# A change to a kernel

A Trainium2 kernel in Tile. Each change is traced through the code before it is run; then its result is given, and at the end why.

## The inputs

From the reference program:

~~~python
D_MODEL = 1024
BATCH = 1
SEQ = 1024
DEPTH = 1
N_MEM = 256
EPS = 1e-6
HEAD_DIM = 64
DIL_PATTERNS = ((128, 1), (512, 4), (2048, 16))
N_GROUPS = len(DIL_PATTERNS)
ATTN_SLOTS = 4
ATTN_HEADS = N_GROUPS * ATTN_SLOTS
ATTN_WIDTH = ATTN_HEADS * HEAD_DIM
ATTN_OUT = ATTN_SLOTS * HEAD_DIM
ROT_DIM = HEAD_DIM // 4
ROPE_THETA = 500000.0
CONV_WIDTH = 768
CONV_K = 3
MEM_HEADS = 4
MEM_HEAD_DIM = 128
MEM_WIDTH = MEM_HEADS * MEM_HEAD_DIM
N_BRANCH = 3
IN_SIZES = (ATTN_WIDTH, ATTN_WIDTH, ATTN_WIDTH, CONV_WIDTH, CONV_WIDTH, CONV_WIDTH,
            MEM_WIDTH, N_BRANCH * D_MODEL)
IN_COLS = sum(IN_SIZES)
IN_SPLITS = tuple(int(c) for c in np.cumsum(IN_SIZES)[:-1])
N_EXPERT_GROUPS = 4
EXPERTS_PER_GROUP = 8
N_EXPERTS = N_EXPERT_GROUPS * EXPERTS_PER_GROUP
TOP_K = 2
EXPERT_FF = 512
MOE_BLOCK = 256
kernel_name = 'hybrid_dilated_conv_mem_hmoe_block'
~~~

The reference program's inputs, by name, type and shape:

~~~text
x: float32 [1, 1024, 1024]
mem: float32 [1, 256, 1024]
positions: int32 [1, 1024]
g_mix: float32 [1, 1024]
g_mem: float32 [1, 1024]
w_in: float32 [1, 1024, 8192]
g_qn_attn: float32 [1, 64]
g_kn_attn: float32 [1, 64]
w_conv: float32 [1, 3, 768]
w_mem_kv: float32 [1, 1024, 1024]
g_qn_mem: float32 [1, 128]
g_kn_mem: float32 [1, 128]
w_proj_attn: float32 [1, 256, 1024]
w_proj_conv: float32 [1, 768, 1024]
w_proj_mem: float32 [1, 512, 1024]
w_out: float32 [1, 1024, 1024]
g_ffn: float32 [1, 1024]
w_router_group: float32 [1, 1024, 4]
b_router_group: float32 [1, 4]
w_router_expert: float32 [1, 1024, 32]
b_router_expert: float32 [1, 32]
w_gate: float32 [1, 32, 1024, 512]
w_up: float32 [1, 32, 1024, 512]
w_down: float32 [1, 32, 512, 1024]
~~~

## The kernel

This version passes the check below. Parts that the changes do not touch are left out, as marked.

~~~python
import math
from fractions import Fraction
from contextlib import ExitStack
import numpy as np
import concourse.bass as bass
import concourse.tile as tile
from concourse import mybir
from concourse.masks import make_identity
from concourse._compat import with_exitstack
F32 = mybir.dt.float32
F32R = mybir.dt.float32r
BF = mybir.dt.bfloat16
I32 = mybir.dt.int32
U32 = mybir.dt.uint32
AF = mybir.ActivationFunctionType
OP = mybir.AluOpType
AX = mybir.AxisListType
PSUM = bass.MemoryType.PSUM
DRAM = bass.MemoryType.DRAM
P = 128
S = 1024
D = 1024
NT = S // P
KT = D // P
EPS = 1e-6
NEG = -1e30
BIG = 1e6
HD = 64
# ... lines 29 to 35 left out
C_Q, C_K, C_V = 0, 768, 1536
# ... lines 37 to 39 left out
class WStream:
    def __init__(self, nc, raw, hl, raw_bufs, hl_bufs):
        self.nc, self.raw, self.hl = nc, raw, hl
# ... lines 43 to 45 left out
    def add(self, shape, loads):
        self.specs.append((shape, loads))
        return len(self.specs) - 1
    def _load(self):
# ... lines 50 to 52 left out
        t = self.raw.tile([P, 512], F32, name="wraw", tag="wraw")
# ... lines 54 to 60 left out
    def _split(self):
        i = self.n_split
        while self.n_raw <= i:
            self._load()
        r = self.raws.pop(i)
        n = r.shape[1]
        t = self.hl.tile([P, 2, 512], F32R, name="whl", tag="whl")
        self.nc.scalar.activation(t[:, 0, :n], r, AF.Copy)
# ... lines 69 to 71 left out
        while self.n_raw < min(len(self.specs), self.n_split + self.raw_bufs):
            self._load()
    def start(self):
        while self.n_raw < min(len(self.specs), self.raw_bufs):
            self._load()
    def get(self, i):
        while self.n_split <= i:
            assert self.n_split < self.n_done + self.hl_bufs
            self._split()
        return self.parts[i]
    def done(self, i):
        assert i == self.n_done
        self.n_done += 1
        self.parts.pop(i)
        self.pump()
    def pump(self, k=1):
        while k > 0 and self.n_split < min(len(self.specs), self.n_done + self.hl_bufs):
            self._split()
            k -= 1
class Emit:
# ... lines 92 to 95 left out
    def later(self, n, fn):
        self.q.append((self.t + n, len(self.q), fn))
    def _due(self, all_=False):
        while True:
            for k, (t, _, fn) in enumerate(self.q):
                if all_ or t <= self.t:
                    self.q.pop(k)
# ... lines 103 to 106 left out
    def unit(self, fn):
        fn()
        self.t += 1
        self._due()
        for h in self.hooks:
            h()
    def flush(self):
        while self.q:
# ... lines 115 to 117 left out
def tile_hybrid_block(ctx, tc, x, mem, positions, g_mix, g_mem, w_in, g_qn_attn, g_kn_attn,
# ... lines 119 to 134 left out
    m8 = ctx.enter_context(tc.tile_pool(name="m8", bufs=2))
# ... lines 136 to 140 left out
    hbuf = dram.tile([S, D], F32, name="hbuf")
    ybuf = dram.tile([2 * S, D], F32, name="ybuf")
    kv_d = dram.tile([P, 2 * D], F32, name="kv_d")
    E = Emit()
    def a8(name, dt=F32):
        return bigA.tile([P, 2, 1024], dt, name=name, tag="a8")
# ... lines 147 to 151 left out
        return tr.tile([P, 512], F32, name=name, tag="tr")
    def smb(name="smb"):
        return sm.tile([P, 512], F32, name=name, tag="sm")
    def st(shape, name, dt=F32, bufs=None):
# ... lines 156 to 161 stand in the diff
        y = st([P, n], f"rq_y{n}")
        nc.vector.tensor_scalar(y.bitcast(I32), a.bitcast(I32), -0.5, float(0x5F3759DF),
                                op0=OP.mult, op1=OP.add)
        t = st([P, n], f"rq_t{n}")
        for _ in range(3):
            nc.vector.scalar_tensor_tensor(t, y, -0.5, y, op0=OP.mult, op1=OP.mult)
            nc.vector.tensor_tensor(t, t, a, OP.mult)
            nc.vector.scalar_tensor_tensor(y, t, 1.5, y, op0=OP.add, op1=OP.mult)
        return y
    def mm3(ps, l, r, first, last):
        (lh, ll), (rh, rl) = l, r
        nc.tensor.matmul(ps, lhsT=lh, rhs=rh, start=first, stop=False)
        nc.tensor.matmul(ps, lhsT=lh, rhs=rl, start=False, stop=False)
        nc.tensor.matmul(ps, lhsT=ll, rhs=rh, start=False, stop=last)
    def split(hi, lo, src, g=None):
        if g is None:
            nc.scalar.activation(hi, src, AF.Copy)
            nc.vector.tensor_tensor(lo, src, hi.bitcast(F32), OP.subtract)
        else:
            nc.scalar.activation(hi, src, AF.Copy, scale=g)
# ... lines 182 to 188 left out
    wraw = dense.enter_context(tc.tile_pool(name="wrawp", bufs=5))
    whl = dense.enter_context(tc.tile_pool(name="whlp", bufs=8))
    ws = WStream(nc, wraw, whl, 5, 8)
    w_in_k = w_in.rearrange("(k p) c -> p k c", p=P)
# ... lines 193 to 205 stand in the diff
        for cb in range(4):
            gch = [blk(w_in_k, 2 * c, 2, C_GATE + b * 1024 + cb * 256, 256) for c in range(4)]
            pch = [blk(wpk, 2 * c, 2, cb * 256, 256) for c in range(nk // 2)]
            W["proj", b].append((gch, pch))
    def plan_conv():
        W["conv"] = []
        for j in range(6):
            W["conv"].append([ws.add([3, 128], [
                (0, 384, (3, 128),
                 w_in_k[:, kt, C_CONV:C_CONV + 2304].rearrange("p (s c) -> p s c", s=3)
                 [:, :, j * 128:(j + 1) * 128])]) for kt in range(KT)])
    def plan_wide(key, wk, c0):
# ... lines 218 to 226 stand in the diff
    W["proj0"] = [blk(w_pa_k, 0, 2, cb * 256, 256) for cb in range(4)]
    plan_conv()
    plan_proj(1, w_proj_conv, 6)
    plan_wide("qm", w_in_k, C_QM)
    plan_proj(2, w_proj_mem, 4)
    w_out_k = w_out.rearrange("(k p) c -> p k c", p=P)
    for h in range(2):
        plan_wide(("out", h), w_out_k, h * 512)
    MH = 128
    msc = MH ** -0.5
    hT = [r8.tile([P, 2, S], F32R, name=f"hT{k}", tag="r8") for k in range(6)]
# ... lines 238 to 251 stand in the diff
        nc.gpsimd.tensor_tensor(qn, qn, g_tile[:, None, :].to_broadcast([P, 4, MH]), OP.mult)
        return qn
    xt = [a8("xt") for _ in range(4)]
    xrow = [xt[i // 2][:, i % 2] for i in range(NT)]
# ... lines 256 to 261 left out
    at = ExitStack()
    atc = at.enter_context(tc.tile_pool(name="atc", bufs=1))
    atp = at.enter_context(tc.tile_pool(name="atp", bufs=2))
    t0s = ExitStack()
    t0 = t0s.enter_context(tc.tile_pool(name="t0", bufs=1))
    junk = t0.tile([P, D], BF, name="junk")
    def square(ss, i, r):
        nc.scalar.activation(junk, r, AF.Square, accum_out=ss[:, i:i + 1])
    ssx_ = [st([P, 4], "ssr4", bufs=2) for _ in range(2)]
    def x_square(half, i):
        square(ssx_[half], i, xrow[4 * half + i])
    def x_scale(half):
        y = rsqrt(ssx_[half], 4, 1.0 / D)
        for i in range(4):
            r = xrow[4 * half + i]
            if i % 2:
                nc.scalar.activation(r, r, AF.Copy, scale=y[:, i:i + 1])
# ... lines 279 to 288 left out
    def rope_tables():
        pi_ = t0.tile([P, NT], I32, name="posi")
# ... lines 291 to 295 left out
        for j in range(8):
            nc.gpsimd.tensor_scalar(ang[:, :, j], pf, float(inv[j]), None, op0=OP.mult)
        two_pi = Fraction(62831853071795864769252867665590057683943387987502, 10 ** 49)
        MAGIC = 1.5 * 2.0 ** 23
        def parts(unit, bits, n):
            c, rem = [], unit
            for _ in range(n):
                q = Fraction(2) ** (math.floor(math.log2(float(rem))) - bits + 1)
                v = int(rem / q) * q
                c.append(float(v))
# ... lines 306 to 312 left out
        def turns(n, a, unit):
            nc.gpsimd.tensor_scalar(n, a, float(1 / unit), MAGIC, op0=OP.mult, op1=OP.add)
# ... lines 315 to 334 left out
        def sines():
            nc.vector.tensor_scalar(tt, ang, -1.0, None, op0=OP.mult)
            nc.vector.tensor_tensor(tt, ang, tt, OP.max)
            hp = float(np.float32(math.pi / 2))
            nc.vector.tensor_scalar(tt, tt, -1.0, hp, op0=OP.mult, op1=OP.add)
            nc.vector.tensor_scalar(tt, tt, float(math.pi / 2 - hp), None, op0=OP.add)
# ... lines 341 to 348 left out
    mtmp = atc.tile([P, 256], F32, name="mtmp")
    par = atc.tile([P, 128], I32, name="par")
    gkm = atc.tile([P, MH], F32, name="gkm")
    zero = atc.tile([P, 256], F32, name="zero")
# ... lines 353 to 356 left out
    def att_consts():
        nc.gpsimd.iota(jp, pattern=[[1, 256]], base=0, channel_multiplier=-1,
                       allow_small_or_imprecise_dtypes=True)
        nc.vector.tensor_scalar(mtmp, jp, 0.0, None, op0=OP.is_ge)
        nc.vector.scalar_tensor_tensor(maskI, jp, 128.0, mtmp, op0=OP.is_le, op1=OP.mult)
        nc.vector.tensor_scalar(maskE[0:64], jp[0:64, :128], 0.0, None, op0=OP.is_ge)
        nc.vector.tensor_scalar(maskE[64:128], jp[64:128, :128], 0.0, None, op0=OP.is_le)
        nc.gpsimd.iota(par, pattern=[[1, 128]], base=128, channel_multiplier=-1)
        nc.vector.tensor_scalar(par, par, 1, None, op0=OP.bitwise_and)
        nc.vector.tensor_scalar(mask3, par, 0.0, None, op0=OP.is_equal)
        for m_ in (maskI, maskE, mask3):
            nc.vector.tensor_scalar(m_, m_, -1.0, -NEG, op0=OP.add, op1=OP.mult)
        nc.gpsimd.dma_start(gkm, bc_rows(g_kn_mem, MH))
# ... lines 370 to 375 stand in the diff
    qT, kT, vv, statg = {}, {}, {}, {}
    def qk_chain(g, t, ps):
        dil = DILS[g]
        sq = smb("sq")
        nc.scalar.activation(sq, ps, AF.Square)
        ss = st([P, 8], "ss8")
        nc.vector.tensor_reduce(ss, sq.rearrange("p (h d) -> p h d", d=HD), AX.X, OP.add)
        y = rsqrt(ss, 8, 1.0 / HD)
        qn = atp.tile([P, 8, HD], F32, name="qn", tag="qn", bufs=3)
        nc.vector.tensor_tensor(qn, ps.rearrange("p (h d) -> p h d", d=HD),
                                y[:, :, None].to_broadcast([P, 8, HD]), OP.mult)
        qv = qn.rearrange("p (s h) d -> p s h d", s=2)
        nc.gpsimd.tensor_tensor(qv, qv, gqk[:, :, None, :].to_broadcast([P, 2, 4, HD]), OP.mult)
        rot = qn[:, :, 0:ROT].rearrange("p h (s e) -> p h s e", s=2)
        rA = atp.tile([P, 8, 2, 8], F32, name="rA", tag="rA", bufs=1)
        rB = atp.tile([P, 8, 2, 8], F32, name="rB", tag="rB", bufs=1)
        for o_, c in ((rA, 0), (rB, 1)):
            for s in range(2):
                nc.gpsimd.tensor_tensor(o_[:, :, s], rot[:, :, s],
                                        cs[:, c, t][:, None, :].to_broadcast([P, 8, 8]), OP.mult)
# ... lines 396 to 401 stand in the diff
                nc.tensor.transpose(p[:, c * P:(c + 1) * P], qf[:, c * P:(c + 1) * P], ident)
            n = P // dil
            L = S // dil
            for c, dst in ((0, qT[g]), (1, kT[g])):
                for pr in range(2):
                    src = p[:, (2 * c + pr) * P:(2 * c + pr + 1) * P].rearrange(
                        "p (i r) -> p r i", r=dil)
                    d = dst[:, pr].rearrange("p (r i) -> p r i", r=dil)[:, :, t * n:(t + 1) * n]
                    if c == 0:
# ... lines 411 to 419 stand in the diff
                    ws.pump(2)
                    for kt in range(4):
                        x_piece(0, kt)
                        ws.pump(kt > 0)
                ps = bank()
                for kt in range(KT):
                    w = ws.get(W["qk", g][kt])
                    mm3(ps, hcols(kt, slice(t * P, (t + 1) * P)), (w[:, 0], w[:, 1]),
                        kt == 0, kt == KT - 1)
                    if t == NT - 1:
                        ws.done(W["qk", g][kt])
                    if (g, t) == (0, 0) and kt + 4 < KT:
                        x_piece(0, kt + 4)
                        x_square(1, kt)
                        ws.pump()
                    if g == 0 and t in (2, 3) and kt % 2:
                        x_piece(1, 4 * (t - 2) + kt // 2)
                if (g, t) == (0, 0):
                    x_scale(1)
                    sines()
                    nc.sync.dma_start(xm, mem.rearrange("(a p) d -> p a d", p=P))
                qk_chain(g, t, ps)
                ws.pump()
            return u
# ... lines 444 to 451 stand in the diff
                return h[:, T * P:(T + 1) * P]
            if dil == 4:
                return h.rearrange("p (i r) -> p r i", r=4)[:, T // 2, (T % 2) * P:(T % 2 + 1) * P]
# ... lines 455 to 460 stand in the diff
                    o = (kt % 2) * 256
                    mm3(ps, (vcols(kt, 0, T), vcols(kt, 1, T)),
                        (w[:, 0, o:o + 256], w[:, 1, o:o + 256]), kt == 0, kt == KT - 1)
                    if T == NT - 1 and kt % 2:
                        ws.done(W["v", g][kt // 2])
                nc.scalar.activation(v[:, T], ps, AF.Copy)
                ws.pump()
            return u
        return [unit(T) for T in range(NT)]
    memT, mrs = [], []
    def mem_rows(kp):
        if kp == 0:
            memT.extend([b8("memT", F32R), b8("memT", F32R)])
        p = trb()
        for b_ in range(2):
            for a in range(2):
                kt = 2 * kp + b_
                nc.tensor.transpose(p[:, (2 * b_ + a) * P:(2 * b_ + a + 1) * P],
                                    xm[:, a, kt * P:(kt + 1) * P], ident)
        for b_ in range(2):
            kt = 2 * kp + b_
            v_ = memT[kt // 4].rearrange("p s (k m) -> p s k m", k=4)
            split(v_[:, 0, kt % 4], v_[:, 1, kt % 4], p[:, b_ * 256:(b_ + 1) * 256],
                  gT[:, 1, kt:kt + 1])
        if kp == 3:
# ... lines 486 to 492 stand in the diff
            ps = bank()
            for kt in range(KT):
                w = ws.get(W[key][kt])
                v_ = memT[kt // 4].rearrange("p s (k m) -> p s k m", k=4)
                c = slice(m_ * P, (m_ + 1) * P)
                mm3(ps, (v_[:, 0, kt % 4, c], v_[:, 1, kt % 4, c]), (w[:, 0], w[:, 1]),
                    kt == 0, kt == KT - 1)
                if m_ == 1:
                    ws.done(W[key][kt])
            stg = atp.tile([P, 512], F32, name="stg", tag="stg", bufs=1)
            r = mrs[0][:, m_:m_ + 1]
            if key == "mv":
# ... lines 505 to 511 stand in the diff
                        nc.tensor.transpose(p[:, h * P:(h + 1) * P], qn[:, h], ident)
                    nc.vector.tensor_copy(stg, p)
# ... lines 514 to 520 stand in the diff
    for i in range(4):
        x_square(0, i)
    x_scale(0)
    def softmax_unit(ps, nh, nk, mask, qt, h0, g):
        pt = atp.tile([P, 512], F32, name="pt", tag="pt", bufs=3)
        sg = statg[g]
        for h in range(nh):
            c = slice(h * nk, (h + 1) * nk)
            nc.vector.tensor_tensor_reduce(out=pt[:, c], in0=ps[h], in1=mask, scale=1.0,
                                           scalar=-3e38, op0=OP.add, op1=OP.max,
                                           accum_out=sg[:, qt, 0, h0 + h:h0 + h + 1])
        nb = st([P, 4], "nb")
        nc.vector.tensor_scalar(nb[:, :nh], sg[:, qt, 0, h0:h0 + nh], -0.125, None, op0=OP.mult)
        for h in range(nh):
            c = slice(h * nk, (h + 1) * nk)
            nc.scalar.activation(pt[:, c], pt[:, c], AF.Exp, bias=nb[:, h:h + 1], scale=0.125,
                                 accum_out=sg[:, qt, 1, h0 + h:h0 + h + 1])
        return pt
    def pT_of(pt):
# ... lines 540 to 542 left out
        r = atp.tile([P, 512], F32, name="pTs", tag="pTs")
        nc.scalar.activation(r, p, AF.Copy)
        return r
    def att_units(g):
        dil = DILS[g]
        L = S // dil
        units = []
        q, k = qT[g], kT[g]
        v = vv[g].rearrange("p a (t c) -> p (a t) c", c=256)
# ... lines 552 to 557 left out
        def interior(r, i0, kt0, qt, pr):
            t0_ = r * L + i0
            def u():
                ps = [bank()[:, :256] for _ in range(2)]
                for h in range(2):
                    nc.tensor.matmul(ps[h],
                                     lhsT=sel(q, 2 * pr + h)[:, t0_:t0_ + P],
                                     rhs=sel(k, 2 * pr + h)[:, kt0 * P:kt0 * P + 256],
                                     start=True, stop=True)
                pt = softmax_unit(ps, 2, 256, maskI, qt, 2 * pr, g)
                def pv():
                    r_ = pT_of(pt)
                    def fin():
                        po = smb("po")
                        for h in range(2):
                            for kb in range(2):
                                c = (2 * h + kb) * P
                                nc.tensor.matmul(
                                    po[h * 64:(h + 1) * 64, :P],
                                    lhsT=v[:, kt0 + kb, (2 * pr + h) * 64:(2 * pr + h + 1) * 64],
                                    rhs=r_[:, c:c + P], start=(kb == 0), stop=(kb == 1))
                        nc.vector.tensor_copy(ov[:, pr, r, i0:i0 + P], po[:, :P])
                    E.later(1, fin)
                E.later(2, pv)
            units.append(u)
        def edge(r, kt_hi, kt_lo, qt):
            base = r * L
            def u():
                ps = four()
                for h in range(4):
                    for s, (i0, kt_) in enumerate(((L - 64, kt_hi), (0, kt_lo))):
                        nc.tensor.matmul(ps[h][s * 64:(s + 1) * 64],
                                         lhsT=sel(q, h)[:, base + i0:base + i0 + 64],
                                         rhs=sel(k, h)[:, kt_ * P:(kt_ + 1) * P],
                                         start=True, stop=True)
                pt = softmax_unit(ps, 4, P, maskE, qt, 0, g)
                def pv():
                    r_ = pT_of(pt)
                    def fin():
                        po = smb("po")
                        for h in range(4):
                            for s, kt_ in enumerate((kt_hi, kt_lo)):
                                c = (h // 2) * P + s * 64
                                nc.tensor.matmul(
                                    po[(h % 2) * 64:(h % 2 + 1) * 64, c:c + 64],
                                    lhsT=v[:, kt_, h * 64:(h + 1) * 64],
                                    rhs=r_[:, h * P + s * 64:h * P + s * 64 + 64],
                                    start=True, stop=True)
                        pv_ = po[:, :256].rearrange("p (a c) -> p a c", a=2)
                        nc.vector.tensor_copy(ov[:, :, r, L - 64:L], pv_[:, :, :64])
                        nc.vector.tensor_copy(ov[:, :, r, 0:64], pv_[:, :, 64:])
                    E.later(1, fin)
                E.later(2, pv)
            units.append(u)
        def diag(T):
            def u():
                ps = four()
                for h in range(4):
                    nc.tensor.matmul(ps[h],
                                     lhsT=sel(q, h)[:, T * P:(T + 1) * P],
                                     rhs=sel(k, h)[:, T * P:(T + 1) * P], start=True, stop=True)
                pt = softmax_unit(ps, 4, P, mask3, T, 0, g)
                def pv():
                    r_ = pT_of(pt)
                    def fin():
                        po = smb("po")
                        for h in range(4):
                            nc.tensor.matmul(
                                po[(h % 2) * 64:(h % 2 + 1) * 64, (h // 2) * P:(h // 2 + 1) * P],
                                lhsT=v[:, T, h * 64:(h + 1) * 64], rhs=r_[:, h * P:(h + 1) * P],
                                start=True, stop=True)
                        nc.vector.tensor_copy(ov[:, :, T, :],
                                              po[:, :256].rearrange("p (a i) -> p a i", a=2))
                    E.later(1, fin)
                E.later(2, pv)
            units.append(u)
# ... lines 634 to 646 left out
        return units
    def put_stats(g):
# ... lines 649 to 654 left out
            q_.dma_start(sd[0:64], sg[64:128, 7])
        elif g == 1:
            v = sd.rearrange("(i r) c -> i r c", r=4)
            q_.dma_start(v[64:192], sg[:, 0:4])
            q_.dma_start(v[192:256], sg[0:64, 4:8])
# ... lines 660 to 680 stand in the diff
        sn = ftp.tile([P, NT, 3, 2, 4], F32, name="sn")
        nc.gpsimd.dma_start(sn.rearrange("p t g a h -> p t (g a h)"),
                            stat_d.rearrange("(t p) g c -> p t (g c)", p=P))
        mx = ftp.tile([P, NT, 4], F32, name="mx")
# ... lines 685 to 690 left out
        mb = mx[:, :, None, :].to_broadcast([P, NT, 3, 4])
# ... lines 692 to 694 left out
        nc.scalar.activation(ee, ee, AF.Exp, scale=0.125)
# ... lines 696 to 701 left out
    def combine(ftp, ee, sel, oT1):
        fT = ftp.tile([12, S], F32, name="fT")
        for hf in range(2):
# ... lines 705 to 708 left out
            nc.scalar.activation(fT[:, hf * 512:(hf + 1) * 512], p[:12], AF.Copy)
        for pr in range(2):
            oT[pr] = b8("oT0", F32R) if pr == 0 else oT1
            for hf in range(2):
                def u(pr=pr, hf=hf):
                    o = slice(hf * 512, (hf + 1) * 512)
                    for g in range(3):
                        ps = bank()
                        nc.tensor.matmul(ps, lhsT=sel[:, 2 * g + pr].rearrange("p a c -> p (a c)"),
                                         rhs=fT[:, o], start=True, stop=True)
                        nc.vector.tensor_tensor(og[g][:, pr, o], og[g][:, pr, o], ps, OP.mult)
                        if g:
                            nc.gpsimd.tensor_tensor(og[0][:, pr, o], og[0][:, pr, o],
                                                    og[g][:, pr, o], OP.add)
                    split(oT[pr][:, 0, o], oT[pr][:, 1, o], og[0][:, pr, o])
                E.later(1 + 2 * pr + hf, u)
    merged = []
    def gate_steps(chunks, jj, o, last, cuts=()):
        pg = bank()
        for kt in range(KT):
            w = ws.get(chunks[kt // 2])
            c = (kt % 2) * 256 + jj * P
            mm3(pg, (w[:, 0, c:c + P], w[:, 1, c:c + P]), hcols(kt, o), kt == 0, kt == KT - 1)
            if last and kt % 2:
# ... lines 733 to 735 left out
        yield pg
    def gate_mm(*a):
        return next(gate_steps(*a))
    def proj_mm(chunks, nk, zT, jj, o, last):
        pp = bank()
        for kt in range(nk):
            w = ws.get(chunks[kt // 2])
            c = (kt % 2) * 256 + jj * P
            mm3(pp, (w[:, 0, c:c + P], w[:, 1, c:c + P]), (zT[kt][:, 0, o], zT[kt][:, 1, o]),
                kt == 0, kt == nk - 1)
            if last and kt % 2:
                ws.done(chunks[kt // 2])
# ... lines 748 to 759 stand in the diff
        def u():
            pp = proj_mm([W["proj0"][cb]], 2, oT, jj, o, last)
            m_ = merged[cb][:, jj, o]
            nc.vector.tensor_tensor(m_, pp, m_, OP.mult)
            ws.pump()
        E.unit(u)
    def project(b, nk, zT, tp_, mid=None, gates={}):
        for cb in range(4):
            gch, pch = W["proj", b][cb]
            for jj, hf, o, last in halves:
                def u(jj=jj, hf=hf, o=o, last=last, cb=cb, gch=gch, pch=pch):
                    pg = gates.pop((cb, jj, hf), None) or gate_mm(gch, jj, o, last)
                    sg = tp_.tile([P, 512], F32, name="sg", tag="sg")
                    nc.scalar.activation(sg, pg, AF.Sigmoid)
                    if mid and last and cb == 3:
                        mid()
                    pp = proj_mm(pch, nk, zT, jj, o, last)
                    m_ = merged[cb][:, jj, o]
                    nc.vector.tensor_tensor(sg, pp, sg, OP.mult)
                    nc.gpsimd.tensor_tensor(m_, m_, sg, OP.add)
# ... lines 780 to 788 stand in the diff
    with tc.tile_pool(name="oT1p", bufs=1) as o1p:
        oT1 = o1p.tile([P, 2, S], F32R, name="oT1")
        with tc.tile_pool(name="ftp", bufs=1) as ftp:
            ee, sel = group_weights(ftp)
            for g_ in gate_units[6:10]:
                E.unit(gate0(*g_))
            combine(ftp, ee, sel, oT1)
            for g_ in gate_units[10:]:
                E.unit(gate0(*g_))
            assert not E.q
        for g_ in gate_units:
            proj0(*g_)
    with tc.tile_pool(name="zp", bufs=1) as zp:
        zT = [b8(f"zT{j}", F32R) for j in range(4)]
        zT += [zp.tile([P, 2, S], F32R, name=f"zT{j}", tag=f"zT{j}") for j in range(4, 6)]
        with tc.tile_pool(name="cvp", bufs=1) as cv:
# ... lines 805 to 807 left out
            for j in range(6):
                cxs = {}
                def cpart(s, hf, j=j):
                    ps = bank()
                    o = slice(hf * 512, (hf + 1) * 512)
                    for kt in range(KT):
                        w = ws.get(W["conv"][j][kt])
# ... lines 815 to 817 left out
                        if s == 1 and hf == 1:
                            ws.done(W["conv"][j][kt])
                    if s == 0:
                        cxs[hf] = cv.tile([P, 512], F32, name="cx", tag="cx", bufs=2)
                        nc.scalar.activation(cxs[hf], ps, AF.Copy)
# ... lines 823 to 825 left out
                    else:
                        y = cv.tile([P, 512], F32, name="yc", tag="cx", bufs=2)
                        nc.scalar.activation(y, up[:, hf * 512:hf * 512 + 512], AF.Copy,
                                             scale=wc[:, j, 0:1])
# ... lines 830 to 836 left out
                for s in (0, 2, 1):
                    for hf in range(2):
                        E.unit(lambda s=s, hf=hf: cpart(s, hf))
        with tc.tile_pool(name="pjc", bufs=2) as pj:
# ... lines 841 to 845 left out
    kvs = mp.tile([P, 2 * D], F32, name="kvs")
    nc.gpsimd.dma_start(kvs, kv_d)
    kmT = kvs[:, 0:D].rearrange("p (h m) -> p h m", h=4)
    vm = kvs[:, D:2 * D].rearrange("p (k c) -> p k c", k=2)
    gqm = mp.tile([P, MH], F32, name="gqm")
    nc.gpsimd.dma_start(gqm, bc_rows(g_qn_mem, MH))
# ... lines 852 to 855 left out
    def mem_q(t):
        ps = bank()
        for kt in range(KT):
            w = ws.get(W["qm"][kt])
            mm3(ps, hcols(kt, slice(t * P, (t + 1) * P)), (w[:, 0], w[:, 1]), kt == 0, kt == KT - 1)
            if t == NT - 1:
                ws.done(W["qm"][kt])
# ... lines 863 to 866 left out
    def mem_qT(t):
        qn = mq.pop(t)
        p = trb()
        for h in range(4):
            nc.tensor.transpose(p[:, h * P:(h + 1) * P], qn[:, h], ident)
        qm = mpt.tile([P, 4, P], F32, name="qm", tag="qm", bufs=1)
        nc.scalar.activation(qm, p.rearrange("p (h m) -> p h m", h=4), AF.Copy)
        return qm
    def mem_s(t, qm):
        sps, nbs = [], []
        for hp in range(2):
# ... lines 878 to 881 left out
            nb = st([P, 2], "mnb")
            nc.vector.tensor_reduce(nb, ps.rearrange("p (h m) -> p h m", h=2), AX.X, OP.max)
            nc.vector.tensor_scalar(nb, nb, -msc, None, op0=OP.mult)
            sps.append(ps)
            nbs.append(nb)
        def softmax():
            dns = []
            for hp in range(2):
                pt = mpt.tile([P, 512], F32, name="mpP", tag="mpP", bufs=4)
                dn = st([P, 2], "mdn")
                for h in range(2):
                    c = slice(h * 256, (h + 1) * 256)
                    nc.scalar.activation(pt[:, c], sps[hp][:, c], AF.Exp, bias=nbs[hp][:, h:h + 1],
                                         scale=msc, accum_out=dn[:, h:h + 1])
                mP[t, hp] = pt
                dns.append(dn)
            for hp in range(2):
                nc.vector.reciprocal(dns[hp], dns[hp])
                pv_ = mP[t, hp].rearrange("p (h m) -> p h m", h=2)
                nc.gpsimd.tensor_tensor(pv_, pv_, dns[hp][:, :, None].to_broadcast([P, 2, 256]),
                                        OP.mult)
        return softmax
    def mem_pT(t, hp):
        pt = mP.pop((t, hp))
# ... lines 906 to 909 left out
        nc.scalar.activation(r_, p, AF.Copy)
# ... lines 911 to 924 left out
    def mem_fill(i):
        jj, hf, o, last = halves[i]
        for pg in gate_steps(W["proj", 2][0][0], jj, o, last, CUTS):
            yield
        mgates[0, jj, hf] = pg
    carry = []
    for t in range(NT + 3):
        def u(t=t):
            q = mem_q(t) if t < NT else mem_fill(t - NT)
            a, b = t - 2, t - 3
            next(q)
            qm = mem_qT(a) if 0 <= a < NT else None
            if carry:
                mem_pv(*carry.pop())
            if t == NT + 2:
                r_ = mem_pT(b, 0)
            next(q)
            soft = mem_s(a, qm) if qm is not None else None
            next(q)
            if 0 <= b and t < NT + 2:
                r_ = mem_pT(b, 0)
            if soft:
                soft()
            next(q)
            if b >= 0:
                mem_pv(b, 0, r_)
                carry.append((b, 1, mem_pT(b, 1)))
            for _ in q:
                pass
            if t < NT:
                mq[t] = head_norm(mpt, mq[t], gqm, 2)
            ws.pump()
        E.unit(u)
    mem_pv(*carry.pop())
    mps.close()
    def msplit(t):
        m_ = m8.tile([P, 2, KT, P], F32R, name="mt", tag="m8")
        for cb in range(4):
            c = slice(2 * cb, 2 * cb + 2)
            split(m_[:, 0, c], m_[:, 1, c], merged[cb][:, :, t * P:(t + 1) * P])
        return m_
# ... lines 966 to 977 left out
    xe = [post.tile([P, D], F32, name=f"xe{i}") for i in range(2)]
    wts = post.tile([P, 2, NT], F32, name="wts")
    pos = post.tile([P, NT, NE], F32, name="pos")
    toti = post.tile([P, 1], I32, name="toti")
    nx = post.tile([P, NE], F32, name="nx")
    idx = post.tile([P, NE], I32, name="idx")
    yrow = post.tile([P, NE], I32, name="yrow")
# ... lines 985 to 990 left out
    gffn = op_.tile([P, D], F32, name="gffn")
    def router_loads():
# ... lines 993 to 997 left out
        nc.gpsimd.dma_start(gffn, bc_rows(g_ffn, D))
    def router_consts():
        nc.gpsimd.tensor_tensor(wr, wr, gfT[:, :, None].to_broadcast([P, KT, 36]), OP.mult)
# ... lines 1001 to 1013 left out
        nc.gpsimd.tensor_copy(aux[:, :, 0], pcol.to_broadcast([P, NT]))
        nc.gpsimd.tensor_scalar(aux[:, :, 1], iot[:, :NT], -64.0, None, op0=OP.add)
        nc.gpsimd.tensor_scalar(prio, iot[:, 0:4], -1.0, 4.0, op0=OP.mult, op1=OP.add)
    E.later(4, router_loads)
    E.later(6, router_consts)
# ... lines 1019 to 1022 left out
    class XStream:
# ... lines 1024 to 1027 left out
        def add(self, kind, src):
            self.specs.append((kind, src))
# ... lines 1030 to 1034 left out
        def load(self, queue=nc.sync):
            kind, src = self.specs[self.n_raw]
            pool, tag = (r8, "r8") if kind == "gu" else (bigA, "a8")
# ... lines 1038 to 1041 left out
        def ahead(self):
            while self.n_raw < min(len(self.specs), self.n_rel + self.n_ahead):
                self.load()
        def piece(self, i):
            while self.n_raw <= i:
                self.load()
            return self.raws[i]
        def release(self, i):
            self.raws.pop(i)
            self.n_rel += 1
            self.ahead()
        def split(self, eng=None):
# ... lines 1054 to 1056 left out
            nc.scalar.activation(t[:, 0], src, AF.Copy)
# ... lines 1058 to 1062 left out
        def get(self, i):
            while self.n_split <= i:
                self.split()
            return self.parts[i]
        def done(self, i):
            assert i == self.n_done
            self.n_done += 1
            self.parts.pop(i)
            for _ in range(2):
# ... lines 1072 to 1090 left out
    class Routing:
        def __init__(self, pool):
            T = lambda name, sh, dt=F32: pool.tile(sh, dt, name=name)
# ... lines 1094 to 1101 left out
        def top2(self, a, b):
# ... lines 1103 to 1106 left out
            nc.vector.tensor_tensor(l_, l_, rsx[:, a:b, None].to_broadcast(bl), OP.mult)
            nc.vector.tensor_tensor(l_, l_, br[:, None, :].to_broadcast(bl), OP.add)
            nc.vector.tensor_reduce(gmx, l_[:, :, 0:4], AX.X, OP.max)
            nc.vector.tensor_tensor(oh, l_[:, :, 0:4], gmx[:, :, None].to_broadcast(b4), OP.is_ge)
            nc.vector.tensor_tensor(oh, oh, prio[:, None, :].to_broadcast(b4), OP.mult)
            gp = st([P, n], f"gp{n}", bufs=1)
            nc.vector.tensor_reduce(gp, oh, AX.X, OP.max)
            nc.vector.tensor_tensor(oh, oh, gp[:, :, None].to_broadcast(b4), OP.is_equal)
            nc.vector.tensor_scalar(oh, oh, -2.0 * NEG, NEG, op0=OP.mult, op1=OP.add)
            nc.vector.tensor_tensor(em, l_[:, :, 4:36].rearrange("p t (g e) -> p t g e", g=4),
                                    oh[:, :, :, None].to_broadcast(b48), OP.min)
# ... lines 1118 to 1124 left out
            for c in range(2):
                nc.vector.tensor_tensor(self.M[:, c, a:b], iot[:, None, :NE].to_broadcast([P, n, NE]),
                                        self.idf[:, a:b, c][:, :, None].to_broadcast([P, n, NE]),
                                        OP.is_equal)
            nc.vector.tensor_tensor(self.M[:, 0, a:b], self.M[:, 0, a:b], self.M[:, 1, a:b], OP.add)
        def ranks(self):
# ... lines 1131 to 1135 left out
            for i in range(NT - 1):
                nc.tensor.matmul(rk[:, i + 1:], lhsT=ones,
                                 rhs=M[:, 0, i][:, None, :].to_broadcast([P, NT - 1 - i, NE]),
# ... lines 1139 to 1141 left out
        def rest(self):
            T = lambda name, sh: st(sh, name, bufs=1)
# ... lines 1144 to 1148 left out
            nc.vector.tensor_tensor(gd, lg[:, :, 0:4], self.gmx[:, :, None].to_broadcast([P, NT, 4]),
                                    OP.subtract)
            nc.scalar.activation(self.ge, gd, AF.Exp)
            nc.vector.memset(nx, 0.0)
            for m_ in range(1, S // CAP):
                nc.vector.scalar_tensor_tensor(nx, pc[:, :NE], float(CAP * m_), nx, op0=OP.is_gt,
                                               op1=OP.add)
            tot = T("tot", [P, 1])
            nc.vector.tensor_reduce(tot, nx, AX.X, OP.add)
            nc.vector.tensor_copy(toti, tot)
            pg = T("pg", [P, NT])
            nc.vector.tensor_reduce(pg, self.ge, AX.X, OP.add)
            nc.vector.reciprocal(pg, pg)
            e2 = T("e2", [P, NT])
            nc.vector.tensor_tensor(e2, self.m8[:, :, 1], self.m8[:, :, 0], OP.subtract)
            nc.scalar.activation(e2, e2, AF.Exp)
# ... lines 1165 to 1167 left out
            nc.vector.tensor_tensor(wts[:, 0], pg, rs, OP.mult)
# ... lines 1169 to 1179 left out
    def slot_rows(pool, e, engs):
        RT[e] = []
        for i in range(NT):
            R = pool.tile([P, P], BF, name="R", tag="R", bufs=8)
            engs[i % len(engs)].tensor_scalar(R, iob, pos[:, i, e:e + 1], None, op0=OP.is_equal)
            RT[e].append(R)
    def pick_weight(w, c, flag):
        s2 = st([P, 2], "pw2", bufs=1)
        nc.vector.tensor_tensor(s2, c[:, 5:7], c[:, 7:9], OP.add)
        nc.vector.tensor_tensor(s2, s2, c[:, 3:5], OP.add)
        nf = st([P, 1], "pwn", bufs=1)
# ... lines 1191 to 1193 left out
    def slots(e):
# ... lines 1195 to 1197 left out
        for i, R in enumerate(RT.pop(e)):
            nc.tensor.matmul(v[:, :n], lhsT=R, rhs=aux[:, i, :n], start=False, stop=(i == NT - 1))
        es = slice(e, e + 1)
        c = st([P, 9], "slc", bufs=1)
        nc.vector.tensor_copy(c[:, :n], v[:, :n])
        nc.vector.scalar_tensor_tensor(idx[:, es], c[:, 1:2], float(P), c[:, 0:1], op0=OP.mult,
                                       op1=OP.add)
        t1 = st([P, 1], "sl1", bufs=1)
        t2 = st([P, 1], "sl2", bufs=1)
        nc.vector.scalar_tensor_tensor(t1, c[:, 1:2], float(P), c[:, 0:1], op0=OP.mult, op1=OP.add)
        nc.vector.tensor_tensor(t2, c[:, 2:3], iot[:, es], OP.not_equal)
        if e in LAST:
            rel = st([P, NT], "rel", bufs=2)
            nc.vector.tensor_scalar(rel, iot[:, :NT], -float(P), 1.0, op0=OP.mult, op1=OP.add)
            nc.vector.tensor_scalar(rel, rel, t1[:, 0:1], None, op0=OP.add)
            w = st([P, 1], "lw", bufs=2)
# ... lines 1214 to 1216 left out
        nc.vector.scalar_tensor_tensor(yrow[:, es], t2, float(S), t1, op0=OP.mult, op1=OP.add)
# ... lines 1218 to 1225 left out
    x1 = [b8("x1") for _ in range(4)]
    for i in range(4):
        nc.sync.dma_start(x1[i], x[2 * i * P:2 * (i + 1) * P].rearrange("(a p) d -> p a d", p=P))
    def scale_rows(t, y):
        h2 = H2.pop(t)
        nc.scalar.activation(h2, h2, AF.Copy, scale=y)
        nc.scalar.dma_start(hbuf[t * P:(t + 1) * P], h2)
    H2 = {}
    def tail(t, hf):
        xr = x1[t // 2][:, t % 2]
        o = slice(hf * 512, (hf + 1) * 512)
        last = late.get("tile")
        sq = smb("sq")
        nc.scalar.activation(sq, xr[:, o], AF.Square, accum_out=ssx[:, t, hf:hf + 1])
        if hf == 1:
            if t == NT - 1:
                H2[t] = m8.tile([P, 2, 1024], F32, name="late", tag="m8")[:, 0]
            elif t == NT - 2:
                H2[t] = last[:, 0]
            else:
                H2[t] = op_.tile([P, D], F32, name="h2", tag="h2", bufs=2)
            nc.gpsimd.tensor_tensor(H2[t], xr, gffn, OP.mult)
        def norm(t0_):
            n = t + 1 - t0_
            ss = st([P, n], f"ss{n}")
            nc.vector.tensor_tensor(ss, ssx[:, t0_:t + 1, 0], ssx[:, t0_:t + 1, 1], OP.add)
            y = rsqrt(ss, n, 1.0 / D)
            nc.vector.tensor_copy(rsx[:, t0_:t + 1], y)
            def scale():
                for i in range(n):
                    scale_rows(t0_ + i, y[:, i:i + 1])
            return scale
        def tp():
            if (hf, t) == (1, NT - 1):
                xT = last[:, 1, 0:512]
# ... lines 1261 to 1266 left out
            nc.scalar.activation(xT, p, AF.Copy)
# ... lines 1268 to 1277 left out
        return norm, tp
    route = Routing(post)
    late = {}
    for hf in range(2):
        for t in range(NT):
            def u(t=t, hf=hf):
# ... lines 1284 to 1286 left out
                m_ = mts.pop((hf, t))
                ps = bank()
                for kt in range(KT):
                    w = ws.get(W["out", hf][kt])
# ... lines 1291 to 1328 left out
    for _ in range(2):
# ... lines 1330 to 1340 left out
    for _ in range(XHL - 2):
# ... lines 1342 to 1354 left out
        ps = bank()
# ... lines 1356 to 1367 left out
        ps = proj_e(0, e, (lambda: actT_e(e - 1)) if e else None)
# ... lines 1369 to 1371 left out
        ps = proj_e(1, e)
# ... lines 1373 to 1385 left out
        ps = [bank(), bank()]
# ... lines 1387 to 1471 left out
    def overflow():
        ov = ExitStack()
        op_ = ov.enter_context(tc.tile_pool(name="ovf", bufs=1))
        T = lambda name, sh, dt=F32: op_.tile(sh, dt, name=name)
# ... lines 1476 to 1594 left out
def kernel(**inputs):
# ... lines 1596 to 1600 left out
    for name in _INS:
        a = np.ascontiguousarray(inputs[name])
        arrays[f"in_{name}_dram"] = a
        args.append(nc.dram_tensor(f"in_{name}_dram", a.shape, mybir.dt.from_np(a.dtype),
                                   kind="ExternalInput").ap())
    for i, (shape, dtype) in enumerate(_OUTS):
        dt = mybir.dt.from_np(np.dtype(dtype))
        args.append(nc.dram_tensor(f"out_{i}_dram", shape, dt, kind="ExternalOutput").ap())
# ... lines 1609 to 1612 left out
~~~

## The check

Each version is built for the chip and then run in the instruction-level simulator with its race detector on. The run must end, and the outputs must be finite and agree with the reference within bounds. A version can fail by a data race, a semaphore race, a deadlock, NaN or inf, wrong values, a read of memory that it has not written, or a refusal by the build. The simulator fills memory that was never written with NaN and refuses most reads of bytes that still belong to an earlier tile. Tile gives a tile its slot at its first write; tiles of one tag take their slots in the order in which the code first writes them, while other ready work may be reordered; a deadlock over slots is found when the kernel is built.

## Change 1, to the kernel above

~~~diff
--- before.py
+++ after.py
@@ -156,6 +156,17 @@
         return small.tile(shape, dt, name=name, tag=name, **({"bufs": bufs} if bufs else {}))
     def bc_rows(ap, n):
         return bass.AP(tensor=ap.tensor, offset=ap.offset, ap=[[0, P], [1, n]])
+    def rsqrt_pool(ss, n, inv_d):
+        a, y, t = (st([P, n], f"rp_{c}{n}", bufs=1) for c in "ayt")
+        nc.gpsimd.tensor_scalar(a, ss, inv_d, EPS, op0=OP.mult, op1=OP.add)
+        nc.gpsimd.tensor_scalar(y.bitcast(I32), a.bitcast(I32), -0.5, float(0x5F3759DF),
+                                op0=OP.mult, op1=OP.add)
+        for _ in range(3):
+            nc.gpsimd.tensor_tensor(t, y, y, OP.mult)
+            nc.gpsimd.tensor_tensor(t, t, a, OP.mult)
+            nc.gpsimd.tensor_scalar(t, t, -0.5, 1.5, op0=OP.mult, op1=OP.add)
+            nc.gpsimd.tensor_tensor(y, y, t, OP.mult)
+        return y
     def rsqrt(ss, n, inv_d):
         a = st([P, n], f"rq_a{n}")
         nc.vector.tensor_scalar(a, ss, inv_d, EPS, op0=OP.mult, op1=OP.add)
@@ -193,13 +204,12 @@
     def blk(wk, k0, nk, c0, ncol):
         return ws.add([nk, ncol], [(0, nk * ncol, (nk, ncol), wk[:, k0:k0 + nk, c0:c0 + ncol])])
     W = {}
-    def plan_qkv(g):
+    def plan_qk(g):
         W["qk", g] = []
         for kt in range(KT):
             W["qk", g].append(ws.add([2, 256], [
                 (0, 256, (256,), w_in_k[:, kt, C_Q + g * 256:C_Q + (g + 1) * 256]),
                 (256, 512, (256,), w_in_k[:, kt, C_K + g * 256:C_K + (g + 1) * 256])]))
-        W["v", g] = [blk(w_in_k, 2 * c, 2, C_V + g * 256, 256) for c in range(4)]
     def plan_proj(b, wp, nk):
         wpk = wp.rearrange("(k p) c -> p k c", p=P)
         W["proj", b] = []
@@ -218,9 +228,11 @@
         W[key] = [blk(wk, kt, 1, c0, 512) for kt in range(KT)]
     w_kv_k = w_mem_kv.rearrange("(k p) c -> p k c", p=P)
     for g in range(3):
-        plan_qkv(g)
-        if g < 2:
-            plan_wide("mk" if g == 0 else "mv", w_kv_k, g * 512)
+        plan_qk(g)
+        if g:
+            plan_wide(("mk", "mv")[g - 1], w_kv_k, (g - 1) * 512)
+        for v_ in ((0, 1), (2,), ())[g]:
+            W["v", v_] = [blk(w_in_k, 2 * c, 2, C_V + v_ * 256, 256) for c in range(4)]
     W["gate0"] = [[blk(w_in_k, 2 * c, 2, C_GATE + cb * 256, 256) for c in range(4)]
                   for cb in range(4)]
     w_pa_k = w_proj_attn.rearrange("(k p) c -> p k c", p=P)
@@ -238,14 +250,12 @@
     hT += [m8.tile([P, 2, S], F32R, name=f"hT{k}", tag="m8") for k in range(6, 8)]
     def hcols(kt, sl):
         return hT[kt][:, 0, sl], hT[kt][:, 1, sl]
-    def head_norm(pool, ps, g_tile, bufs, r=None):
+    def head_norm(pool, ps, g_tile, bufs):
         sq = smb("sq")
-        nc.scalar.activation(sq, ps, AF.Square, **({} if r is None else {"scale": r}))
+        nc.scalar.activation(sq, ps, AF.Square)
         ss = st([P, 4], "ss4")
         nc.vector.tensor_reduce(ss, sq.rearrange("p (h d) -> p h d", d=MH), AX.X, OP.add)
         y = rsqrt(ss, 4, 1.0 / MH)
-        if r is not None:
-            nc.vector.tensor_scalar(y, y, r, None, op0=OP.mult)
         qn = pool.tile([P, 4, MH], F32, name="mqn", tag="mqn", bufs=bufs)
         nc.vector.tensor_tensor(qn, ps.rearrange("p (h d) -> p h d", d=MH),
                                 y[:, :, None].to_broadcast([P, 4, MH]), OP.mult)
@@ -370,6 +380,7 @@
         for kk in range(3):
             nc.gpsimd.dma_start(wc[:, :, kk], w_conv[0, kk].rearrange("(j p) -> p j", p=P))
         nc.gpsimd.memset(zero, 0.0)
+        nc.scalar.activation(mtmp[:, 0:1], zero[:, 0:1], AF.Exp)
         for i in range(2 * S // P):
             nc.sync.dma_start(ybuf[i * P:(i + 1) * P].rearrange("p (a c) -> p a c", a=4),
                               zero[:, None, :].to_broadcast([P, 4, 256]))
@@ -396,6 +407,8 @@
         nc.gpsimd.tensor_tensor(rot[:, :, 0], rA[:, :, 0], rB[:, :, 1], OP.subtract)
         nc.gpsimd.tensor_tensor(rot[:, :, 1], rA[:, :, 1], rB[:, :, 0], OP.add)
         def tp():
+            if t == 0:
+                qT[g], kT[g] = a8("qT"), a8("kT")
             p = trb()
             qf = qn.rearrange("p h d -> p (h d)")
             for c in range(4):
@@ -411,9 +424,9 @@
                         nc.scalar.activation(d, src, AF.Copy)
                     else:
                         nc.vector.tensor_copy(d, src)
-        E.later({NT - 2: 4, NT - 1: 6}.get(t, 3), tp)
+        lag = {NT - 2: 4, NT - 1: 6} if g == 0 else {NT - 2: 2, NT - 1: 2}
+        E.later(4 if t == 0 else lag.get(t, 3), tp)
     def qk_units(g):
-        qT[g], kT[g] = a8("qT"), a8("kT")
         def unit(t):
             def u():
                 if (g, t) == (0, 0):
@@ -444,8 +457,6 @@
         return [unit(t) for t in range(NT)]
     def v_units(g):
         dil = DILS[g]
-        vv[g] = a8("vv")
-        v = vv[g].rearrange("p a (t c) -> p (a t) c", c=256)
         def vcols(kt, part, T):
             h = hT[kt][:, part]
             if dil == 1:
@@ -455,6 +466,9 @@
             return h.rearrange("p (i r) -> p r i", r=8)[:, T, :]
         def unit(T):
             def u():
+                if T == 0:
+                    vv[g] = a8("vv")
+                v = vv[g].rearrange("p a (t c) -> p (a t) c", c=256)
                 ps = bank()[:, :256]
                 for kt in range(KT):
                     w = ws.get(W["v", g][kt // 2])
@@ -486,7 +500,7 @@
             ss = st([P, 2], "ssr2", bufs=1)
             for a in range(2):
                 square(ss, a, xm[:, a])
-            mrs.append(rsqrt(ss, 2, 1.0 / D))
+            mrs.append(rsqrt_pool(ss, 2, 1.0 / D))
             t0s.close()
     def mem_kv(key, m_):
         def u():
@@ -505,7 +519,15 @@
                 nc.scalar.activation(stg, ps, AF.Copy, scale=r)
                 nc.gpsimd.dma_start(kv_d[:, D + m_ * 512:D + (m_ + 1) * 512], stg)
             else:
-                qn = head_norm(atp, ps, gkm, 1, r)
+                qn = atp.tile([P, 4, MH], F32, name="mkn", tag="mkn", bufs=2)
+                nc.scalar.activation(qn.rearrange("p h d -> p (h d)"), ps, AF.Copy, scale=r)
+                sq = stg.rearrange("p (h d) -> p h d", d=MH)
+                nc.gpsimd.tensor_tensor(sq, qn, qn, OP.mult)
+                ss = st([P, 4], "ssm4")
+                nc.vector.tensor_reduce(ss, sq, AX.X, OP.add)
+                y = rsqrt_pool(ss, 4, 1.0 / MH)
+                nc.gpsimd.tensor_tensor(qn, qn, y[:, :, None].to_broadcast([P, 4, MH]), OP.mult)
+                nc.gpsimd.tensor_tensor(qn, qn, gkm[:, None, :].to_broadcast([P, 4, MH]), OP.mult)
                 def tp():
                     p = trb()
                     for h in range(4):
@@ -514,7 +536,7 @@
                     nc.gpsimd.dma_start(
                         kv_d[:, 0:D].rearrange("p (h m) -> p h m", h=4)[:, :, m_ * P:(m_ + 1) * P],
                         stg.rearrange("p (h m) -> p h m", h=4))
-                E.later(2, tp)
+                E.later(6, tp)
             ws.pump()
         return u
     sines = rope_tables()
@@ -660,21 +682,20 @@
             q_.dma_start(v[0:64], sg[64:128, 4:8])
         else:
             q_.dma_start(sd.rearrange("(i t) c -> i t c", t=8), sg)
-    def att_group(g, fillers):
+    def att_group(g, before, fillers, at):
         statg[g] = st([P, NT, 2, 4], "statg", bufs=2)
         for u in qk_units(g):
             E.unit(u)
-        for i, u in enumerate(v_units(g)):
+        for u in before:
             E.unit(u)
-            if g == 0 and i == 0:
-                att_consts()
-            if g == 0 and 1 < i < 6:
-                mem_rows(i - 2)
         units = att_units(g)
         for i, u in enumerate(units):
+            while at and at[0] == i:
+                E.unit(fillers.pop(0))
+                at.pop(0)
             E.unit(u)
-            if i in (1, len(units) - 1):
-                E.unit(fillers.pop(0))
+        for u in fillers:
+            E.unit(u)
         E.later(4, lambda: put_stats(g))
     oT = {}
     def group_weights(ftp):
@@ -748,12 +769,17 @@
         return pp
     halves = [(jj, hf, slice(hf * 512, (hf + 1) * 512), jj == 1 and hf == 1)
               for jj in range(2) for hf in range(2)]
-    def gate0(cb, jj, hf, o, last):
+    def gate0(cb, jj, hf, o, last, raw=False):
         def u():
             if len(merged) <= cb:
                 merged.append(a8("merged"))
             pg = gate_mm(W["gate0"][cb], jj, o, last)
-            nc.scalar.activation(merged[cb][:, jj, o], pg, AF.Sigmoid)
+            m_ = merged[cb][:, jj, o]
+            if raw:
+                nc.scalar.activation(m_, pg, AF.Copy)
+                E.later(12, lambda: nc.scalar.activation(m_, m_, AF.Sigmoid))
+            else:
+                nc.scalar.activation(m_, pg, AF.Sigmoid)
             ws.pump()
         return u
     def proj0(cb, jj, hf, o, last):
@@ -780,9 +806,19 @@
                     ws.pump()
                 E.unit(u)
     gate_units = [(cb,) + h for cb in range(4) for h in halves]
-    att_group(0, [mem_kv("mk", 0), mem_kv("mk", 1)])
-    att_group(1, [mem_kv("mv", 0), mem_kv("mv", 1)])
-    att_group(2, [gate0(*g_) for g_ in gate_units[:2]])
+    def first_v(i, u):
+        def f():
+            u()
+            if i == 1:
+                att_consts()
+            if 2 < i < 7:
+                mem_rows(i - 3)
+        return f
+    att_group(0, [first_v(i, u) for i, u in enumerate(v_units(0))], v_units(1),
+              [1, 2, 4, 6, 8, 10, 12, 14])
+    att_group(1, [mem_kv("mk", 0), mem_kv("mk", 1)], v_units(2), [0, 1, 2, 4, 6, 7, 9, 11])
+    att_group(2, [mem_kv("mv", 0), mem_kv("mv", 1)],
+              [gate0(*g_, raw=True) for g_ in gate_units[:2]], [0, 2])
     for g_ in gate_units[2:6]:
         E.unit(gate0(*g_))
     at.close()
~~~

### Trace

1. Hunks, in order.
- `rsqrt_pool`: new, Pool engine, `small` tags `rp_a{n}`, `rp_y{n}`, `rp_t{n}`, `bufs=1`.
- `plan_qk` and the plan loop: order of weight-stream indices.
- `head_norm`: loses `r`.
- `att_consts`: an `AF.Exp` from `zero` into `mtmp[:, 0:1]`.
- `qk_chain.tp`: allocates `qT`, `kT` (tag `a8`) at t = 0; new lags.
- `v_units`: `vv[g]` allocated at T = 0.
- `mem_rows`, `mem_kv`: Pool rsqrt; tag `mkn`, 2 slots; `stg` used as square buffer; lag 6.
- `att_group`: `before`, `fillers`, `at`.
- `gate0`: `raw`, with the sigmoid 12 units later.
- Callers: `first_v`, new lists.

2. Weight stream. `done` asserts `i == self.n_done`, so use order must equal plan order. Plan: g=0 gives qk0, v0, v1; g=1 gives qk1, mk, v2; g=2 gives qk2, mv, nothing; then gate0. Use: group 0 runs `qk_units(0)`, `v_units(0)` as `before`, `v_units(1)` as fillers; group 1 runs qk1, mk, v2; group 2 runs qk2, mv, gates. These agree. Column offset is `(g - 1) * 512`: mk 0, mv 512, as before. Each phase holds at most 8 split tiles (qk and mk 8, v 4, gate 4), within `hl_bufs` 8. Closed.

3. Filler lists. Every filler not taken by `at` is run by `for u in fillers: E.unit(u)`. So a wrong index could shift work but lose none, and `at` holds as many entries as fillers (8, 8, 2), so `fillers.pop(0)` never meets an empty list. `at` inside `att_group` is the parameter; the later `at.close()` is the outer stack.

4. Is `qT[g]` set when used? Let qk unit 0 be at time T. The t=0 `tp` is due T+4; t=1 is due T+1+3 = T+4 as well. `_due` scans the queue in append order, so t=0 is found first and creates the tiles. For g=1, t=5 and t=6 are due T+8, t=7 T+9. Two `before` units bring the clock to T+10, so `q, k = qT[g], kT[g]` in `att_units` follows all of them. For g=0, t=6 is due T+10 and t=7 T+13, and eight v units reach T+16. `vv[0]` is made in `before`, `vv[1]` among group 0's fillers, `vv[2]` among group 1's, each complete before its `att_units` call or reads. Closed.

5. `qn` has 3 slots, and t=0 now lags 4. In unit 3, `qn`(0), (1), (2) are live and `qn`(3) wants a slot while `tp`(0) is emitted only after unit 3's body. Does this lock? `qn`(0) is freed by the PE transposes of `tp`(0). These need `qn`(0), already written, and a `trb` slot whose earlier holders (`x_piece`) have copies that come before `qn`(3) in code. Unit 3's matmuls do not need `qn`(3). The DVE multiply waits, the PE goes on, the slot frees. No cycle even with each queue in code order.

6. `stg` has `bufs=1`. Let mk unit 0 be at A. Formerly the first write of mk's `stg` was the `tensor_copy(stg, p)` in `tp`. Now it is `nc.gpsimd.tensor_tensor(sq, qn, qn, OP.mult)` in the unit. `stg`(0) lives from A to its DMA in the `tp` due at A+6; `stg`(1) is first written at A+1. So Pool's square for unit A+1 needs a release whose last accessor, `nc.gpsimd.dma_start(kv_d..., stg)`, is later in code on the same Pool queue. In strict code order this would hang.

7. Slots are taken at first write, and other ready work may be moved ahead of a blocked first write. Is `tp`(0) independent of square(1)? It needs `mkn`(0), finished by unit A's Pool work. It needs a `tr` slot: earlier `tr` users are the qk `tp`s of t=6, 7, and possibly `pT_of`, whose allocation is left out; none consumes `sq`(1) or its rsqrt. It then needs the DVE copy and the DMA. What waits on square(1) is `ssm4`(1), the second `rsqrt_pool`, the scaling and `tp`(1). `tp`(1) follows `tp`(0) in code, so it does not hold an earlier `tr` slot. `mkn` has two slots, so the ACT copy of unit A+1 proceeds and frees its PSUM bank, and the weight `done` calls do not wait. The square can thus be placed after the DMA without a cycle. The lag makes a stall on Pool, and the risk rests on that reordering.

8. `mv` uses of `stg` come in group 2, after `tp`(1) at A+7, with their own immediate DMA. `mrs[0]` is tag `rp_y2`, allocated once, so its one slot is not reused before the mv reads. `rp_*4` tags are reused by mk 1 only after mk 0's scaling has read `y`.

9. Numerics of the mk path. ACT copies `ps` with `scale=r`, squares are summed, `y` is the inverse root of mean plus EPS, then `qn` times `y` times `gkm`. The old path squared `r * ps`, then multiplied `y` by `r`: the same result. `rsqrt_pool`: t = y·y·a, then 1.5 − 0.5t, then y·t, three Newton trips with the same seed. The seed uses integer views through fp32 arithmetic; the Trainium skill says GPSIMD's ordinary elementwise path computes in fp32. Rounding of the seed is repaired by Newton. All operands are SBUF; `ps` is PSUM and read only by ACT, which respects the rule that GPSIMD has no PSUM access.

10. `att_consts`: the memset writes `zero` before the Exp reads it; `mtmp` was last read by `maskI`, ordered by tile dependencies. `mem_rows` moves to i = 3..6 of v0, so kp = 3 closes `t0s` still before group 0's attention; `junk` is last used just above the close.

11. Slots of `a8`: group 0 adds `vv1` early, giving `qT0`, `kT0`, `vv0`, `vv1`, plus possibly the output tile (left out). The four `xt` are last read by x pieces at t=3. `qT1` is first written at lag 4, when the last attention `fin`, due three units after its unit, has been emitted. `merged[0]` precedes group 2's first `fin`, as it did. `memT` now lives until mv in group 2, but mv comes before that group's attention writes. The pool sizes are left out, yet no slot wait points at later dependent work. `atp` grows by 2 KiB net (`mkn` 2 × 2 KiB against `mqn` 2 KiB); the total cannot be formed.

12. Raw gates. With f0 at time 0, u0, u1, f1 at 3, u2..u7 to 9, gates 10..13: the sigmoids fall at 12 and 15. `assert not E.q` comes ten units later than 13, and `proj0`, the first reader of `merged`, comes after it. The sigmoid is in place, SBUF, once per slice. Closed.

13. Forecast: a pass is expected. The riskiest new access is the early write of the single `stg` slot; it closes because `tp`(0) and its DMA depend on nothing after that write and may be scheduled ahead. What remains is a slot deadlock if they are not, then SBUF space.

Verdict before the run: it passes the check (chance of passing: 73 in 100).

### Result

The version deadlocked.

~~~text
DeadlockException: Deadlock detected!
Tile stg_2599 (needed by I-2602, InstTensorTensor from kernel.py::525) is waiting for a slot of tag 'stg' (without tag= or offset=, a tile's tag is its name) of pool 'atp' (bufs=1); all of that tag's slots are held by stg_2493.
Tile wraw_3122 (needed by I-3123, InstDMACopy from kernel.py::58) is waiting for a slot of tag 'wraw' (without tag= or offset=, a tile's tag is its name) of pool 'wrawp' (bufs=5); all of that tag's slots are held by wraw_2561, wraw_2570, wraw_2579, wraw_2588, wraw_2597.
If the tiles on a line above must be live at the same time, raise bufs= for their tag or give some of them another tag.
  line 1645, in kernel: with _tile.TileContext(nc) as tc:
~~~

## Trying a fix

Step 6 found this: `stg_2599` is the second mk square's tile, and `stg_2493`, the first's, holds the only slot. Step 7's reordering did not rescue it. The square needs another buffer; tag `pt` of `atp` has equal size and is idle between attention groups.

~~~diff
--- before.py
+++ after.py
@@ -522,5 +522,5 @@
                 qn = atp.tile([P, 4, MH], F32, name="mkn", tag="mkn", bufs=2)
                 nc.scalar.activation(qn.rearrange("p h d -> p (h d)"), ps, AF.Copy, scale=r)
-                sq = stg.rearrange("p (h d) -> p h d", d=MH)
+                sq = atp.tile([P, 4, MH], F32, name="mksq", tag="pt", bufs=3)
                 nc.gpsimd.tensor_tensor(sq, qn, qn, OP.mult)
                 ss = st([P, 4], "ssm4")
~~~

Each mk `stg` is again first written by the copy in its `tp`, directly before its DMA, so no second write stands between. The squares use a 2 KiB slot of `pt` and free it at the reduce; group 0's `pt` readers are emitted during the eight qk units before. No space is added. The `wraw` line should vanish as a follower. A hidden second deadlock, the space total or a wrong value remains possible. Chance of passing: 80 in 100.

The patched version passed the check.

The pass confirms that moving the square off `stg` cures the deadlock, with the rest of the change kept. It does not separately prove the reading of the `wraw` line, and the patched version was not run on a chip. The squares now take turns with the softmax tiles in the three `pt` slots. Raising `stg` to `bufs=2` would cost 2 KiB more and is untested.

## Why change 1 failed

One slot serves one live tile from its first write to its last access; that rule comes from the message and the check's text. A write must not wait for a slot that is freed only by work that is itself held behind that write. Here the DMA that ends `stg`(0) is issued from Pool, behind the square that waits for its slot. The message names the waiting square and the tile that holds the slot; that the release is stuck through the order on Pool is read from the code, since the message does not list what held `tp`(0) back. Before the change, `stg` on the mk path was first written inside `tp`, just ahead of its DMA, so no slot was held across units.

On a chip. The build stops while the instructions are being ordered, so no program exists and nothing reaches a chip.

The trace in hindsight. Step 6 had the fact that decides the case, and step 7 dismissed it with "The square can thus be placed after the DMA without a cycle". It counted on the scheduler to bring `tp`(0), emitted after the unit at A+5, ahead of a square emitted in the unit at A+1, although in this kernel Pool issues its work in code order. It followed data dependences and the `tr` and `mkn` slots, and set aside step 6's own fact that the square and the releasing DMA are both issued from Pool.

`bufs=1`, adjacent mk units in `before` and `E.later(6, tp)` show the inverted order before any run. Step 13 repeats step 7's error. The recounted unit times in steps 4, 6 and 12 hold. The patched version leaves the lag of 6 and the Pool squares in place, so neither was a fault by itself.

To carry over. When a change moves a tile's first write from a deferred closure into its unit, compare the tag's `bufs` with how many units run before the closure's last access. If a later unit's first write needs a slot that only work emitted afterwards frees, ask whether that work can go ahead while the write waits. It can in step 5's case: the DVE write of `qn`(3) waits for PE transposes emitted after it, and the patched version, which keeps this, passes. Where the freeing work is issued from the same engine as the waiting write, as here, or depends on what that engine has yet to do, do not rely on reordering to free the slot.
